# A change to a kernel

A Trainium2 kernel in Tile. Each change is traced through the code before it is run; then its result is given, and at the end why.

## The inputs

From the reference program:

~~~python
D_MODEL = 1024
BATCH = 1
SEQ = 256
DEPTH = 2
D_FF = 2816
DN_HEADS = 4
DN_HEAD_DIM = 128
DN_KEY_DIM = DN_HEADS * DN_HEAD_DIM
DN_VAL_DIM = DN_HEADS * DN_HEAD_DIM
DN_CONV = 4
DN_CHUNK = 64
CV_CHANNELS = 512
CV_KERNEL = 31
MLA_HEADS = 4
MLA_Q_LORA = 384
MLA_KV_LORA = 256
MLA_NOPE = 128
MLA_ROPE = 64
MLA_V = 128
ATTN_BLOCK = 128
ROPE_THETA = 10000.0
N_BRANCHES = 3
DEEPNORM_ALPHA = (2 * DEPTH) ** 0.25
DEEPNORM_BETA = (8 * DEPTH) ** -0.25
NORM_EPS = 1e-5
IN_SIZES = (DN_KEY_DIM, DN_KEY_DIM, DN_VAL_DIM, DN_VAL_DIM, DN_HEADS, DN_HEADS,
            2 * CV_CHANNELS, MLA_Q_LORA, MLA_KV_LORA, MLA_ROPE, N_BRANCHES * D_MODEL)
D_IN = sum(IN_SIZES)
DEPTH_2 = 1
D_MIX = D_MODEL
D_LRU = D_MIX // 2
D_ATTN = D_MIX - D_LRU
N_LRU_BLOCKS = 8
LRU_BLOCK = D_LRU // N_LRU_BLOCKS
CONV_WIDTH = 4
LRU_C = 8.0
N_HEADS = 8
HEAD_DIM = D_ATTN // N_HEADS
MOBA_BLOCK = 256
MOBA_TOPK = 3
Q_CHUNK = 32
REL_BUCKETS = 32
REL_MAX_DIST = 128
N_GROUPS = 4
EXPERTS_PER_GROUP = 8
def setup_inputs(seed=0):
    out = dict(first_inputs(seed))
    for name, value in second_inputs(seed + 1).items():
        if name != "x":
            out[name + "_2"] = value
    return out
def setup_inputs(seed=0):
    import zlib
    import numpy as np
    out = dict(_drawn_inputs(seed))
    spreads = {}
    factors = {'b_gate': 8.0,
     'dn_a_log': 3.704,
     'dn_norm_w': 27.286,
     'cv_glu_b': 8.0,
     'cv_dw_b': 8.0,
     'cv_ln_g': 8.0,
     'cv_ln_b': 8.0,
     'cv_b_pw2': 8.0,
     'mla_q_norm_w': 8.0,
     'mla_kv_norm_w': 8.0,
     'b_ada_2': 3.498,
     'conv_b_2': 6.182,
     'w_gate_a_2': 2.793,
     'b_gate_a_2': 55.992,
     'b_gate_x_2': 8.0,
     'norm_lru_g_2': 8.0,
     'norm_attn_g_2': 8.0,
     'ln1_b_2': 2.717,
     'b_router_group_2': 56.506,
     'b_router_expert_2': 54.953,
     'ln2_b_2': 2.76}
    for name, (base, spread) in spreads.items():
        noise = np.random.default_rng([zlib.crc32(name.encode()), seed]).standard_normal(out[name].shape)
        drawn = base * np.exp(spread * noise) if base else spread * noise
        out[name] = jnp.asarray(drawn.astype(out[name].dtype))
    for name, factor in factors.items():
        out[name] = (out[name] * factor).astype(out[name].dtype)
    return out
~~~

## The kernel

This version passes the check below. Parts that the changes do not touch are left out, as marked.

~~~python
import numpy as np
from contextlib import ExitStack
import concourse.bass as bass
import concourse.tile as tile
from concourse import mybir
F32 = mybir.dt.float32
F32R = mybir.dt.float32r
I32 = mybir.dt.int32
AF = mybir.ActivationFunctionType
OP = mybir.AluOpType
AX = mybir.AxisListType
PSUM = bass.MemoryType.PSUM
UNIT = 1024
# ... lines 14 to 18 left out
        self.units = []
# ... lines 20 to 29 left out
def rows(w, k):
# ... lines 31 to 40 left out
    tiles = [[rows(w, k)[:, c:c + 128] for k in range(nk)] for c in cols]
# ... lines 42 to 52 left out
    tiles = lambda c0, n: [c0 + 128 * i for i in range(n)]
# ... lines 54 to 79 left out
    ], axis=1)
# ... lines 81 to 99 left out
    before = np.zeros((128, 240))
# ... lines 101 to 109 left out
V_OWN, V_BEF, V_TAP, V_INV, N_CONV = 0, 240, 480, 720, 976
M_ID, M_UP, M_LOW, M_LEV, M_NEG, M_LEV_T, N_CONST = 0, 1, 2, 3, 10, 11, 12 * 128
# ... lines 112 to 125 left out
def moe_units(lay, p):
    router = np.concatenate([p["w_router_group_2"], p["w_router_expert_2"]], axis=1)
    lay.add([rows(router, k) for k in range(8)])
    for e in range(32):
        w1, w3, w2 = p["w1_2"][e], p["w3_2"][e], p["w2_2"][e]
# ... lines 131 to 141 left out
    ], axis=1)
# ... lines 143 to 155 left out
        self.tiles = tiles
# ... lines 157 to 162 left out
class K:
    def __init__(self, ctx, tc, ap):
        self.tc, self.nc, self.ap = tc, tc.nc, ap
        nc = self.nc
        P = lambda name, bufs, **k: ctx.enter_context(tc.tile_pool(name=name, bufs=bufs, **k))
        self.const = P("const", 1)
# ... lines 169 to 182 left out
        self.sums = P("sums", 4, space=PSUM)
# ... lines 184 to 189 left out
        self.cm = self.const.tile([128, N_CONST], F32, name="cm")
        nc.sync.dma_start(self.cm[:, :128], ap["consts"][:, :128])
        self.ident = self.mask(M_ID)
# ... lines 193 to 201 left out
    def later(self):
        ins = self.nc.sync.dma_start(self.cm[:, 128:], self.ap["consts"][:, 128:])
        self.after(ins, self.fetched)
        self.cv = self.const.tile([128, 1024], F32, name="cv", tag="cv", bufs=1)[:, :N_CONV]
# ... lines 206 to 209 left out
    def ta(self, name, dt=F32):
        return self.pa.tile([128, 512], dt, name=name, tag="pa")
    def t2(self, name, dt=F32):
        return self.pb.tile([128, 512], dt, name=name, tag="pb")
# ... lines 214 to 221 left out
    def unit(self, n=UNIT, where="w", gain=None, behind=None):
# ... lines 223 to 225 left out
        ins = nc.sync.dma_start(raw[:, :n], self.ap["wpk"][u][:, :n])
# ... lines 227 to 236 left out
        if where == "w":
            wh = self.wh_p.tile([128, UNIT], F32R, name="wh")
            wl = self.wl_p.tile([128, UNIT], F32R, name="wl")
        elif where == "g":
            w = self.gt.tile([128, 2, UNIT], F32R, name="wg", tag="gate")
            wh, wl = w[:, 0], w[:, 1]
        else:
            wh, wl = (self.bt.tile([128, UNIT], F32R, name=n, tag=n) for n in ("bh", "bl"))
        hi, lo = self.split(wh[:, :n], wl[:, :n], raw[:, :n], gain)
        last = self.hold.pop() if where == "w" and self.hold else None
        for ins, other in zip((hi, lo), last or ()):
            self.after(ins, other)
        return wh, wl
    def after(self, ins, other):
        self.tc.add_manual_dep(ins.ins, other.ins.name,
                               mybir.DependencyInfo(mybir.DependencyClass.NoSync, mybir.DependencyReason.DATA),
                               reason="order")
    def mm3(self, out, a, b, start, stop, skip=False):
        nc = self.nc
        (ah, al), (bh, bl) = a, b
        nc.tensor.matmul(out, ah, bh, start=start, stop=False, skip_group_check=skip)
        nc.tensor.matmul(out, ah, bl, start=False, stop=False, skip_group_check=skip)
        return nc.tensor.matmul(out, al, bh, start=False, stop=stop, skip_group_check=skip)
# ... lines 260 to 265 left out
    def warm(self, n, behind, *operands, tag="tr"):
        p = self.bank(tag)
        for _ in range(n):
            ins = self.nc.tensor.matmul(p, *operands, start=True, stop=True)
            self.after(ins, behind)
            behind = ins
# ... lines 272 to 276 left out
    def gen_a(self, xT, ncol, use, tag="gu", nk=8):
        xh, xl = xT
        nc = self.nc
        if nk == 8:
            for c in range(0, ncol, 2):
                s = self.ta("both").rearrange("p (j t) -> p j t", j=2)
                for j in range(2):
                    wh, wl = self.unit()
                    p = self.bank(tag)
                    for k in range(8):
                        ks = slice(128 * k, 128 * k + 128)
# ... lines 288 to 296 left out
        for c in range(0, ncol, 2):
            p = self.bank(tag).rearrange("p (j t) -> p j t", j=2)
            for j in range(2):
                if (c + j) % per == 0:
                    wh, wl = self.unit(min(per, ncol - c - j) * nk * 128)
# ... lines 302 to 309 left out
    def gen_b(self, xT, n, use, tag="gu", nk=8, where="w"):
        xh, xl = xT
        per = UNIT // n
        units = []
        for t in range(2):
            p = self.bank(tag)
            ts = slice(128 * t, 128 * t + 128)
            for k in range(nk):
                if t == 0 and k % per == 0:
                    units.append(self.unit(min(per, nk - k) * n, where[len(units) % len(where)]))
                wh, wl = units[k // per]
# ... lines 321 to 326 left out
    def residual(self, acc, xT, t):
        ts = slice(128 * t, 128 * t + 128)
# ... lines 329 to 333 left out
    def out_b(self, xT, acc, nk=8, pat="wwgwbwwg"):
        xh, xl = xT
        units = [self.unit(where=pat[k]) for k in range(nk)]
        for t in range(2):
            ts = slice(128 * t, 128 * t + 128)
            for k in range(nk):
                wh, wl = units[k]
# ... lines 341 to 344 left out
    def ffn(self, xT, coef, part, feed=None, rows=None):
        nc, nch = self.nc, 11
        xh, xl = xT
        acc = self.acc_banks()
        units = {}
# ... lines 350 to 358 left out
        def products(g, c, t, ds):
            for d in ds:
                wh, wl = units[c][d // 2]
                s = slice(512 * (d % 2), 512 * (d % 2) + 512)
                ts = slice(128 * t, 128 * t + 128)
                ins = self.mm3(g, (xh[:, d, ts], xl[:, d, ts]), (wh[:, s], wl[:, s]), d == 0, d == 7, bool(feed))
            return ins
        def gu(c, t, *prev):
# ... lines 367 to 389 left out
        def down(c, t):
            hh, hl = hid.pop((c, t))
            for half in range(2):
                for k in range(2):
                    wh, wl = units[c][4 + k]
                    s = slice(512 * half, 512 * half + 512)
                    ks = slice(128 * k, 128 * k + 128)
# ... lines 397 to 400 left out
        if feed:
# ... lines 402 to 407 left out
            gs = [self.bank("gu") for _ in range(2)]
# ... lines 409 to 449 left out
    def rsqrt(self, out, in_, add, mul=1.0):
        nc, n = self.nc, in_.shape[-1]
        v = self.sm(n, "rsv")
        nc.vector.tensor_scalar(v, in_, mul, add, op0=OP.mult, op1=OP.add)
# ... lines 454 to 460 left out
    def stats(self, src, eps, behind=None):
# ... lines 462 to 471 left out
    def norm_out(self, accs, eps, gb):
        nc = self.nc
        o = [self.gt.tile([128, 2, 1024], F32, name="o", tag="gate")[:, 0] for _ in range(2)]
        st, ins = [], None
        for acc in accs:
            mu, rs = self.stats(acc, eps, ins)
            shift = self.sm(1, "shift")
            ins = nc.vector.scalar_tensor_tensor(shift, mu, -1.0, rs, op0=OP.mult, op1=OP.mult)
            st.append((mu, rs, shift))
        for t, (acc, (mu, rs, shift), m) in enumerate(zip(accs, st, (512, 768))):
# ... lines 482 to 484 left out
            ins = nc.gpsimd.tensor_tensor(out=o[t][:, s], in0=o[t][:, s], in1=gb[1][:, s], op=OP.add)
# ... lines 486 to 493 left out
    def layer_norm(self, acc, eps, ln, row, xT, store=False):
# ... lines 495 to 497 left out
        for t in range(2):
            mu, rs = self.stats(acc[t], eps)
            for k in range(2):
# ... lines 501 to 504 left out
                trs, ends = self.transpose_split(n, xT, 4 * k, t)
# ... lines 506 to 516 left out
        for tr in self.turns:
            self.after(tr, ins)
        self.turns = []
    def transpose_split(self, src, xT, d0, t):
        p = self.bank("tr")
        trs = self.transposes(p, [src[:, 128 * j:128 * j + 128] for j in range(4)])
        ts = slice(128 * t, 128 * t + 128)
# ... lines 524 to 576 left out
        st.half = self.const.tile([128, 28], F32, name="half", tag="half", bufs=1)
# ... lines 578 to 591 left out
        acc = self.acc_banks()
# ... lines 593 to 607 left out
    def latents(self, st):
# ... lines 609 to 615 left out
        def use_c(t, p):
            ss = self.sm(3, "ss")
            jq = self.t2("jq")
# ... lines 619 to 622 left out
            s2 = self.sm(2, "s2")
# ... lines 624 to 634 left out
            ts = slice(128 * t, 128 * t + 128)
# ... lines 636 to 647 left out
    def qkv(self, st):
        nc = self.nc
        st.ch = {}
        C = lambda i: st.cols[:, i:i + 1]
# ... lines 652 to 668 left out
    def delta(self, st):
# ... lines 670 to 723 left out
        for t in range(2):
            ts = slice(128 * t, 128 * t + 128)
# ... lines 726 to 729 left out
            E, ET = self.ta("E"), self.ta("ET")
# ... lines 731 to 752 left out
            X, XT = self.ta("X"), self.ta("XT")
# ... lines 754 to 782 left out
            R = self.ta("R")
# ... lines 784 to 803 left out
            if t == 0:
# ... lines 805 to 810 left out
                for h in range(4):
                    nc.scalar.activation(kd[:, H[h]], pk[:, H[h]], AF.Copy, scale=ed[:, h:h + 1])
# ... lines 813 to 815 left out
                S = self.ta("S")
                nc.scalar.activation(S, pS, AF.Copy)
            else:
                pqs = self.bank("acc")
                for h in range(4):
                    nc.tensor.matmul(pqs[:, H[h]], ch["q", h][:, ts], S[:, H[h]], start=h == 0, stop=True, skip_group_check=True)
                for h in range(4):
                    nc.vector.scalar_tensor_tensor(o[:, H[h]], pqs[:, H[h]], c1(eg, h), o[:, H[h]], op0=OP.mult, op1=OP.add)
            st.o.append(o)
            yield
    def delta_out(self, st):
        nc = self.nc
        st.yT = self.new_bT()
        for t in range(2):
            o = st.o[t]
            ss = self.sm(4, "sso")
            jq = self.t2("jq")
            for h in range(4):
                hs = slice(128 * h, 128 * h + 128)
                nc.scalar.activation(jq[:, hs], o[:, hs], AF.Square, accum_out=ss[:, h:h + 1])
# ... lines 836 to 847 left out
    def others(self, st):
        nc, xT, row = self.nc, st.xT, st.row
        C = lambda i: st.cols[:, i:i + 1]
# ... lines 851 to 853 left out
        for m0, m1 in ((0, 128), (128, 240)):
            p = self.bank("tr")
            nc.tensor.matmul(p[:m1 - m0], self.cv[:31, V_TAP + m0:V_TAP + m1], tap[:31], start=True, stop=True)
            u = self.t2("U")
            nc.scalar.activation(u[:m1 - m0], p[:m1 - m0], AF.Copy)
            U.append(u)
        hc = [self.t2("hc") for _ in range(2)]
        def use_glu(c, p):
            i = c // 2
            sg = self.t1("sgl")
            nc.scalar.activation(sg, p[:, 1], AF.Tanh, scale=0.5, bias=st.half[:, i:i + 1])
# ... lines 865 to 869 left out
        def conv():
            ht, kk, ns = [], [], []
            for t in range(2):
                pt = self.bank("tr")
# ... lines 874 to 876 left out
                ht.append(h)
            yield
            def forward(t):
                for u, (m0, m1) in zip(U, ((0, 128), (128, 240))):
                    p = self.bank("tr")
                    n = m1 - m0
                    nc.tensor.matmul(p[:n], self.cv[:, V_OWN + m0:V_OWN + m1], ht[t], start=True, stop=t == 0)
                    if t:
                        nc.tensor.matmul(p[:n], self.cv[:, V_BEF + m0:V_BEF + m1], ht[0], start=False, stop=True)
# ... lines 886 to 889 left out
                    kk.append(q)
            def inverse(t):
                pt = self.bank("tr")
                nc.tensor.matmul(pt, self.cv[:, V_INV:V_INV + 128], kk[2 * t], start=True, stop=False)
                nc.tensor.matmul(pt, self.cv[:113, V_INV + 128:V_INV + 256], kk[2 * t + 1][:113], start=False, stop=True)
# ... lines 895 to 901 left out
                nc.vector.tensor_scalar(n, pt, mv[:, :1], rs, op0=OP.subtract, op1=OP.mult)
                ns.append(n)
            def turn(t):
                pt = self.bank("tr")
                self.transposes(pt, [ns[t][:, 128 * i:128 * i + 128] for i in range(4)])
                ts = slice(128 * t, 128 * t + 128)
                for i in range(4):
                    nc.scalar.activation(yc[i // 2].rearrange("p (j t) -> p j t", j=2)[:, i % 2, ts],
                                         pt[:, 128 * i:128 * i + 128], AF.Silu, scale=C(C_LNG + i), bias=C(C_LNB + i))
# ... lines 911 to 922 left out
        def gate(b):
            g = st.gate[b] = self.gt.tile([128, 8, 256], F32, name="gate", tag="gate")
            def f(c, p):
                for j in range(2):
                    i = 4 + 8 * b + c + j
                    nc.scalar.activation(g[:, c + j], p[:, j], AF.Tanh, scale=0.5, bias=st.half[:, i:i + 1])
# ... lines 929 to 936 left out
        def use_qr(t, p):
# ... lines 938 to 946 left out
            for dst, a, b, op in ((o5[:, :, :32], x1, x2, OP.subtract), (o5[:, :, 32:], x2, x1, OP.add)):
# ... lines 948 to 952 left out
            pt = self.bank("tr")
            self.transposes(pt, [ro[:, 128 * j:128 * j + 128] for j in range(4)])
            ts = slice(128 * t, 128 * t + 128)
            for j, dst in enumerate((qrT, krT)):
                nc.scalar.activation(dst.rearrange("p (j t) -> p j t", j=2)[:, :, ts],
                                     pt[:, 256 * j:256 * j + 256].rearrange("p (j t) -> p j t", j=2), AF.Copy)
        yield from self.gen_b(st.cq, 256, use_qr, nk=3)
# ... lines 960 to 965 left out
        yield from self.gen_a(st.cq, 4, keep(qn), nk=3)
        yield from self.gen_a(st.ckv, 4, keep(kn), nk=2)
        def use_v(t, p):
            v = self.t2("vv")
            nc.scalar.activation(v, p, AF.Copy)
            vv.append(v)
        yield from self.gen_b(st.ckv, 512, use_v, nk=2)
# ... lines 973 to 976 left out
        g2 = gate(2)
        oT = self.new_bT()
        yield from self.attention(st, qn, kn, vv, qrT, krT, oT, g2)
        yield from g2
# ... lines 981 to 983 left out
        yield from self.gen_a(oT, 8, first, nk=4)
# ... lines 985 to 990 left out
        yield from self.gen_a(ycT, 8, second, nk=4)
        st.z = []
        def use_z(t, p):
# ... lines 994 to 998 left out
            st.z.append(z)
        yield from self.gen_b(xT, 512, use_z)
        yield from gate(0)
    def attention(self, st, qn, kn, vv, qrT, krT, oT, between):
        nc = self.nc
        sc = 192.0 ** -0.5
        neg = self.mask(M_NEG)
        for i in range(2):
# ... lines 1007 to 1011 left out
            banks = [self.bank("tr") for _ in range(nk)]
            P = [self.t2("P") for _ in range(nk)]
            sv, pv = [], []
            for h in range(4):
                s = banks[h * nk // 4][:, (h * w) % 512:(h * w) % 512 + w]
                sv.append(s)
                pv.append(P[h * nk // 4][:, (h * w) % 512:(h * w) % 512 + w])
# ... lines 1019 to 1021 left out
            for b, bk in enumerate(banks):
                v = bk.rearrange("p (h k) -> p h k", h=n)
                nc.vector.tensor_add(v[:, :, w - 128:], v[:, :, w - 128:], neg[:, None, :].to_broadcast([128, n, 128]))
                nc.vector.tensor_reduce(m[:, n * b:n * b + n], v, axis=AX.X, op=OP.max)
            nc.vector.tensor_scalar_mul(nm, m, -sc)
            for h in range(4):
                nc.scalar.activation(pv[h], sv[h], AF.Exp, scale=sc, bias=nm[:, h:h + 1], accum_out=sums[:, h:h + 1])
# ... lines 1029 to 1034 left out
            for kt in range(nk):
                pp = self.bank("tr")
# ... lines 1037 to 1039 left out
                PT.append(t)
            po = self.bank("tr")
# ... lines 1042 to 1065 left out
    def ada(self, part):
        nc = self.nc
        if part == 0:
            self.mod2 = self.const.tile([128, 2, 48], F32, name="mod2")
        if part == 3:
            cols = self.cols2 = self.const.tile([128, N_COLS2], F32, name="cols2", tag="cols", bufs=1)
            nc.sync.dma_start(cols, self.ap["mix2cols"])
            self.lam = self.const.tile([128, 12], F32, name="lam")
# ... lines 1074 to 1078 left out
        c = [self.ta("c") for _ in range(2)]
# ... lines 1080 to 1082 left out
        for i in range(12):
            j = 12 * part + i
            for k in range(2):
                raw = self.ta("ada")
                nc.sync.dma_start(raw, self.ap["wada"][j][:, 512 * k:512 * k + 512])
                ins = nc.vector.scalar_tensor_tensor(raw, raw, 1.0, c[k], op0=OP.mult, op1=OP.mult,
                                                     accum_out=self.mod2[:, k, j:j + 1])
                self.after(ins, self.behind)
# ... lines 1091 to 1102 left out
    def mod_rows(self, js, g=None, behind=None):
        nc = self.nc
        if g is None:
            g = self.gt.tile([128, 8, 256], F32, name="mrow", tag="gate").rearrange("p a b -> p (a b)")
        out = []
        for n, j in enumerate(js):
            for half in range(2):
                p = self.bank("tr")
                for i in range(4):
                    col = self.mod[:, 8 * j + 4 * half + i:8 * j + 4 * half + i + 1]
                    ins = nc.tensor.matmul(p[:, 128 * i:128 * i + 128], col.to_broadcast([128, 128]), self.ident,
                                           start=True, stop=True)
                    if behind:
                        self.after(ins, behind)
                nc.scalar.activation(g[:, 1024 * n + 512 * half:1024 * n + 512 * half + 512], p, AF.Copy)
            out.append(g[:, 1024 * n:1024 * n + 1024])
        return out
    def norm_mod(self, src, eps, gb, h, js, xT, rows=None, ready=None):
        nc = self.nc
        sc, sh = (self.mod[:, 8 * j:8 * j + 8] for j in js)
        half = [slice(512 * k, 512 * k + 512) for k in range(2)]
        lows = []
        def back(t):
            ts = slice(128 * t, 128 * t + 128)
            for x, r in zip(xT, rows[t]):
# ... lines 1128 to 1138 stand in the diff
            s1, s2, w = self.sm(2, "s1"), self.sm(2, "s2"), self.sm(6, "w")
            for s, xk, k in zip(half, x, range(2)):
                n = self.t2("n")
                nc.vector.scalar_tensor_tensor(n, xk, mu, gb[0][:, s], op0=OP.subtract, op1=OP.mult)
                nc.vector.scalar_tensor_tensor(h[t][:, s], n, rs, gb[1][:, s], op0=OP.mult, op1=OP.add,
                                               accum_out=s1[:, k:k + 1])
# ... lines 1145 to 1163 stand in the diff
                nc.scalar.activation(v, h[t][:, s], AF.Identity, bias=w[:, 3:4], scale=w[:, 2:3])
                p = self.bank("tr")
                trs = self.transposes(p, [v[:, 128 * j:128 * j + 128] for j in range(4)])
                u = self.t2("u").rearrange("p (d t) -> p d t", d=4)
# ... lines 1168 to 1182 stand in the diff
            if t and not rows:
# ... lines 1184 to 1189 stand in the diff
        cols = self.cols2
        C = lambda i: cols[:, i:i + 1]
        flat = lambda p: p.rearrange("p j t -> p (j t)")
        sp, hb = self.lam[:, :4], self.lam[:, 4:]
        vv = []
        def use_v(t, p):
            v = self.t2("vv")
            nc.scalar.activation(v, p, AF.Copy)
            vv.append(v)
        gv = self.gen_b(xT, 512, use_v, where="ppqq")
        self.warm(4, next(gv), self.ident, self.cm[:, :512])
# ... lines 1201 to 1203 left out
        g1, = self.mod_rows((2,))
        bias = self.gt.tile([128, 8, 2, 128], F32, name="bias", tag="gate")
        nc.sync.dma_start(bias.rearrange("p a b c -> p (a b c)"), self.ap["relbias"])
        nc.vector.tensor_add(bias[:, :, 1], bias[:, :, 1], self.mask(M_NEG)[:, None, :].to_broadcast([128, 8, 128]))
# ... lines 1208 to 1212 left out
        def use_k(c, p):
            for j in range(2):
                t = self.ta("kz")
# ... lines 1216 to 1221 left out
        def use_x(c, p):
# ... lines 1223 to 1230 left out
            xc.append(o)
        la, gi = [], []
        def gates():
# ... lines 1234 to 1236 left out
            wg = [self.ta("wg") for _ in range(2)]
            for k in range(2):
                nc.scalar.activation(wg[k], raw[:, 512 * k:512 * k + 512], AF.Copy)
            for c in range(0, 4, 2):
                yield
                for k, lst in enumerate((la, gi)):
                    p = self.bank("gu")
                    o = self.ta("rg")
                    for j in range(2):
# ... lines 1246 to 1248 left out
                        nc.scalar.activation(o[:, js], p[:, js], AF.Tanh, bias=hb[:, 4 * k + c + j:4 * k + c + j + 1], scale=0.5)
                        if k == 0:
                            nc.vector.tensor_scalar(o[:, js], o[:, js], 1.0, sp[:, c + j:c + j + 1], op0=OP.add, op1=OP.mult)
                    lst.append(o)
            yield
        hs = []
        def lru():
            aa2, ah = [], []
            for i in range(2):
                th, a2, a = self.ta("th"), self.ta("a2"), self.ta("a")
                nc.scalar.activation(th, la[i], AF.Tanh)
                nc.scalar.activation(a2, la[i], AF.Exp, scale=2.0)
# ... lines 1261 to 1264 left out
                aa2.append(a2)
                ah.append(a)
            for i in range(2):
                nc.scalar.activation(aa2[i], aa2[i], AF.Sqrt)
            for i in range(2):
                nc.vector.tensor_mul(gi[i], gi[i], aa2[i])
                hl = self.ta("hl")
# ... lines 1272 to 1274 left out
                hs.append(hl)
        mT, aT = self.new_bT(), self.new_bT()
        rs, ra = self.sm(2, "rs4"), self.sm(2, "ra")
        def attention(i):
# ... lines 1279 to 1284 left out
            for hg in range(2):
                Ps = [self.t2("P") for _ in range(nk)]
                for b in range(nk):
                    bk = self.bank("acc" if i else "tr")
# ... lines 1289 to 1293 left out
                    bsl = bias[:, h0:h0 + n, 2 - nk:].rearrange("p h b k -> p h (b k)")
                    nc.vector.scalar_tensor_tensor(v3(Ps[b]), v3(bk), 0.125, bsl, op0=OP.mult, op1=OP.add)
                    nc.vector.tensor_reduce(nm[:, h0:h0 + n], v3(Ps[b]), axis=AX.X, op=OP.max, negate=True)
                for m in range(4):
                    hh = 4 * hg + m
                    Ph = Ps[m * nk // 4][:, (m * w) % 512:(m * w) % 512 + w]
                    nc.scalar.activation(Ph, Ph, AF.Exp, bias=nm[:, hh:hh + 1], accum_out=sums[:, hh:hh + 1])
                    sv.append(Ph)
                yield
            for hg in range(2):
                for kt in range(nk):
                    pp = self.bank("tr")
# ... lines 1306 to 1308 left out
            po = self.bank("tr")
# ... lines 1310 to 1318 left out
            ss, jq = self.sm(1, "ssa"), self.t2("jq")
            nc.scalar.activation(jq, o, AF.Square, accum_out=ss)
# ... lines 1321 to 1324 left out
        def use_y(c, p):
            if c:
                ys.append(flat(p))
            else:
                g = self.t2("gel")
                nc.scalar.activation(g, flat(p), AF.Copy)
                ys.append(g)
        def joined():
            for i, src in enumerate(ys):
# ... lines 1334 to 1339 left out
                nc.scalar.activation(sq, hs[i], AF.Square)
                sqs.append(sq)
# ... lines 1342 to 1346 left out
        lru()
        next(y)
        joined()
        acc, units, part = {}, [self.unit(where=w, gain=C(D_NA + i)) for i, w in enumerate("wwww")], {}
        units += [self.unit(where=w, gain=C(D_NL + i)) for i, w in enumerate("wwpp")]
# ... lines 1352 to 1362 stand in the diff
            nc.vector.scalar_tensor_tensor(r, p, n[:, t:t + 1], g1[:, s], op0=OP.mult, op1=OP.mult)
            return r
        half = [slice(512 * k, 512 * k + 512) for k in range(2)]
        def attended(t):
            for k, p in enumerate(out(aT, t, range(4))):
# ... lines 1368 to 1371 left out
        pn = self.bank("gu")
        for t in range(2):
            for j in range(2):
                nc.tensor.matmul(pn[:, t:t + 1], sqs[0][:, 256 * j + 128 * t:256 * j + 128 * t + 128], self.ones,
                                 start=j == 0, stop=j == 1)
        self.rsqrt(rs, pn[:, :2], 1e-5, 1.0 / 512)
        acc[0] = out(mT, 0, range(4, 8))
        def res(t, q):
# ... lines 1380 to 1386 stand in the diff
        return res
    def cuts(self, tile):
        at = 0
        def cut(p, n):
            nonlocal at
# ... lines 1392 to 1394 left out
    def router(self, xT, late):
# ... lines 1396 to 1400 left out
        nc.vector.tensor_add(fold, self.ident[:72, :36], self.ident[:72, 36:72])
# ... lines 1402 to 1407 left out
        wide = lambda a, n: a.to_broadcast([128, 2, n])
# ... lines 1409 to 1411 left out
        wx = self.wh_p.tile([128, UNIT], F32R, name="wh")[:, :576].rearrange("p (k n) -> p k n", k=8)
        r3 = raw[:, :288].rearrange("p (k n) -> p k n", k=8)
        nc.scalar.activation(wx[:, :, :36], r3, AF.Copy)
        self.after(nc.vector.tensor_sub(wx[:, :, 36:], r3, wx[:, :, :36].bitcast(F32)), self.squares)
        p = self.bank("gu")[:72, :256]
# ... lines 1417 to 1419 left out
        lt = self.t1("lt")
        self.behind = nc.scalar.activation(lt[:72], p, AF.Identity, bias=rb[:72, :1])
        L = self.bank("gu")[:, :72].rearrange("p (t n) -> p t n", t=2)
        for t in range(2):
            self.logits = nc.tensor.matmul(L[:, t], lt[:72, 128 * t:128 * t + 128], fold, start=True, stop=True)
        groups = new(4)
# ... lines 1426 to 1432 stand in the diff
            m, hot, place = new(1), new(n), new(1)
            nc.vector.tensor_reduce(m, x, axis=AX.X, op=OP.max)
            nc.vector.tensor_tensor(out=hot, in0=x, in1=wide(m, n), op=OP.is_equal)
            nc.vector.tensor_tensor(out=hot, in0=hot, in1=down[:, :, :n], op=OP.mult)
            nc.vector.tensor_reduce(place, hot, axis=AX.X, op=OP.max)
            nc.vector.tensor_tensor(out=hot, in0=hot, in1=wide(place, n), op=OP.is_equal)
            return m, hot
        mg, hg = best(g4, 4)
        E = new(32)
# ... lines 1442 to 1444 left out
            nc.vector.tensor_tensor(out=E[:, t].rearrange("p (g e) -> p g e", g=4),
                                    in0=e32[:, t].rearrange("p (g e) -> p g e", g=4),
                                    in1=hg[:, t].unsqueeze(2).to_broadcast([128, 4, 8]), op=OP.add)
        m1, A = best(E, 32)
        nc.vector.scalar_tensor_tensor(E, A, 4.0 * NEG, E, op0=OP.mult, op1=OP.add)
# ... lines 1450 to 1461 stand in the diff
            nc.vector.tensor_tensor(out=H, in0=B, in1=wide(w2, 32), op=OP.mult)
            nc.vector.tensor_add(G, G, H)
            gx = mo.tile([128, 2, 64], F32R, name="gx")
            self.split(gx[:, :, :32], gx[:, :, 32:], G)
            return gx
        return A, B, weights
    def moe(self, xT, rows, late, h):
        nc, tc = self.nc, self.tc
        self.stage.close()
        mo = self.mo = self.stage.enter_context(tc.tile_pool(name="mo", bufs=1))
        pool_ps = self.psums
        pool_ps.close()
        self.ps = pool_ps.enter_context(tc.tile_pool(name="ps1", bufs=1, space=PSUM))
        acc = self.opened
# ... lines 1476 to 1481 left out
        cut = self.cuts(self.wl_p.tile([128, UNIT], F32R, name="wl"))
        before, ones, er, C, M, C2, act, before2, hot = (
            cut(p, n) for p, n in ((128, 128), (128, 128), (32, 32), (128, 66), (128, 128), (128, 128), (64, 4), (32, 64), (64, 136)))
# ... lines 1485 to 1489 left out
        nc.vector.memset(one_f, 1.0)
        for ins in (nc.vector.tensor_sub(before, self.mask(M_UP), self.ident),
                    nc.vector.tensor_scalar(ones, self.ident, 0.0, 1.0, op0=OP.mult, op1=OP.add),
                    nc.vector.tensor_scalar_mul(zeros, self.ident, 0.0),
                    nc.vector.tensor_copy(er, ef),
# ... lines 1495 to 1501 stand in the diff
        nc.scalar.activation(M[:, :, 32:], M[:, :, :32].bitcast(F32), AF.Copy)
        for t in range(2):
            nc.vector.tensor_tensor_scan(C[:, t, 1:], one_f, M[:, t, :32].bitcast(F32), 0.0, op0=OP.mult, op1=OP.add)
        mm = nc.tensor.matmul
        upto = self.bank("gu")[:1, :32]
        for t in range(2):
            mm(upto, ones[:, :1], C[:, t, 1:], start=t == 0, stop=t == 1)
        pe = self.bank("gu")[:64, :4]
# ... lines 1510 to 1513 left out
            mm(pe[:, 2:], C2[:, t], ones[:, :2], start=t == 0, stop=t == 1)
        base = self.bank("tr")[:, :64].rearrange("p (t e) -> p t e", t=2)
        for t in range(2):
            mm(base[:, t], before, M[:, t, :32], start=True, stop=False)
            if t:
# ... lines 1519 to 1529 stand in the diff
        raw_tiles = [self.raw_p.tile([128, UNIT], F32, name="raw") for _ in range(3)]
        held = [mo.tile([128, UNIT], F32, name="held%d" % n) for n in range(4)]
        for _ in range(2):
            more = self.gt.tile([128, 2, 1024], F32, name="raw", tag="gate")
            raw_tiles += [more[:, i] for i in range(2)]
# ... lines 1535 to 1544 left out
        def parts(raw, q, behind=(), to=None):
            if to:
                wh, wl = to
            elif q < 2:
                wh, wl = ahead[q]
            elif q < 4:
                wh, wl = new_w()
            else:
                wh, wl = (self.bt.tile([128, UNIT], F32R, name=n, tag=n) for n in ("bh", "bl"))
            hi = nc.scalar.activation(wh, raw, AF.Copy)
            lo = nc.vector.tensor_sub(wl, raw, wh.bitcast(F32))
            for ins, other in zip((hi, lo), behind):
                self.after(ins, other)
            return wh, wl
        def load(e, q):
            return parts(fetch(e, q), q)
        new_w = lambda: (self.wh_p.tile([128, UNIT], F32R, name="wh"), self.wl_p.tile([128, UNIT], F32R, name="wl"))
# ... lines 1562 to 1564 left out
        e = entry(opens, 0)
        early = [fetch(e, q) for q in range(4)]
        st, end, t1, t2, act2 = S[:, 0:1], S[:, 1:2], S[:, 4:8], S[:, 8:12], S[:, 12:16]
# ... lines 1568 to 1572 left out
        rank = self.bank("gu")
        nc.scalar.activation(before2.rearrange("p (a b) -> p a b", a=2), before[:32, None, :32].bitcast(F32).to_broadcast([32, 2, 32]), AF.Copy)
        self.warm(2, mm(rank[:64, :4], before2, act[:32], start=True, stop=True), *idle)
        key = S[:, 16:20]
        nc.vector.scalar_tensor_tensor(key, act.bitcast(F32), 64.0, rank[:64, :4], op0=OP.mult, op1=OP.subtract)
        nc.vector.tensor_tensor(out=hot[:, :, :32], in0=key.unsqueeze(2).to_broadcast([64, 4, 32]),
                                in1=self.down[:64, None, :].to_broadcast([64, 4, 32]), op=OP.is_equal)
        pl = self.bank("gu")[:32, :132]
        mm(pl[:, :128].rearrange("p (c j) -> p c j", c=4), er, hot[:32, :, :32], start=True, stop=True)
        self.warm(2, mm(pl[:, 128:], ones[:32, :32], act[:32], start=True, stop=True), *idle)
        pos = mo.tile([128, 2, 2], F32, name="pos")
        P = self.wl_p.tile([128, UNIT], F32R, name="wl").rearrange("p (t r) -> p t r", t=2)
        jk = self.t1("jk")
        for t in range(2):
            for i, X in enumerate((A, B)):
                nc.vector.scalar_tensor_tensor(jk[:, :32], base[:, t], 1.0, X[:, t], op0=OP.mult, op1=OP.mult,
                                               accum_out=pos[:, t, i:i + 1])
        def place(s, behind=None):
            nonlocal placed
            for t in range(2):
                ins = nc.vector.tensor_scalar(P[:, t, s], iota[:, s], pos[:, t, 0:1], None, op0=OP.is_equal)
                if behind:
                    self.after(ins, behind)
                placed = nc.vector.scalar_tensor_tensor(P[:, t, s], iota[:, s], pos[:, t, 1:2], P[:, t, s].bitcast(F32),
                                                        op0=OP.is_equal, op1=OP.add)
        placed = None
# ... lines 1599 to 1606 left out
        nc.vector.tensor_reduce(R[:, :, 33], six, axis=AX.X, op=OP.max)
# ... lines 1608 to 1614 left out
        listed = nc.vector.tensor_copy(table, R[:, :, :32])
        place(slice(256, 512), listed)
        def gather(xs, s, per, bank):
            n = s.stop - s.start
            for k in range(0, 8, per):
                for i in range(2):
                    p = bank()[:, :per * n].rearrange("p (d r) -> p d r", d=per)
                    for d in range(per):
                        for t in range(2):
                            mm(p[:, d], rows[t][i][:, 128 * (k + d):128 * (k + d) + 128], P[:, t, s], start=t == 0, stop=t == 1)
# ... lines 1625 to 1631 left out
        nc.vector.tensor_reduce(R[:, :, 32], R[:, :, :32], axis=AX.X, op=OP.max)
# ... lines 1633 to 1636 left out
        tags = iter(("tr", "gu") * 4)
# ... lines 1638 to 1641 left out
        PT = mo.tile([128, 4, 256], F32R, name="PT")
        def gates():
            self.after(nc.vector.tensor_scalar(t1, lo[:64], 129.0, end, op0=OP.add, op1=OP.is_le), placed)
            nc.vector.tensor_scalar(t2, lo[:64], 128.0, st, op0=OP.add, op1=OP.is_ge)
            nc.vector.tensor_mul(t1, t1, t2)
# ... lines 1647 to 1653 stand in the diff
            self.after(nc.vector.tensor_scalar(mask, iota[:64], st, None, op0=OP.is_ge), placed)
            nc.vector.scalar_tensor_tensor(mask, iota[:64], end, mask, op0=OP.is_lt, op1=OP.mult)
            pg = self.bank("tr")[:64]
            for t in range(2):
                mm(pg, gx[:, t], P[:, t], start=t == 0, stop=t == 1)
            mine = self.wh_p.tile([128, UNIT], F32R, name="wh")[:64]
            nc.vector.tensor_mul(mine[:, :512], mask, pg)
            yield
            pi = self.bank("tr")[:, :136]
# ... lines 1663 to 1666 left out
            for c in range(0, 4, 2):
                p = self.bank("tr")
# ... lines 1669 to 1673 left out
        def turn(h, tag="tr"):
# ... lines 1675 to 1677 left out
            split.append(self.split(hh, hl, p[:, :256]))
            return hh, hl
        split = []
        def down(w, hT, y):
            for half in range(2):
                s = slice(512 * half, 512 * half + 512)
                for k in range(2):
                    ks = slice(128 * k, 128 * k + 128)
                    self.mm3(y[half], (hT[0][:, ks], hT[1][:, ks]), (w[k][0][:, s], w[k][1][:, s]), False, k == 1, True)
        def finish(c, y):
            for half in range(2):
                s = slice(512 * half, 512 * half + 512)
                nc.vector.tensor_mul(yg[:, s], y[half], g2[:, s])
# ... lines 1691 to 1704 left out
        def gu(g, c, w, ds):
            for d in ds:
                s = slice(512 * (d % 2), 512 * (d % 2) + 512)
                i = self.mm3(g, (chunks[c][0][:, d], chunks[c][1][:, d]), (w[d // 2][0][:, s], w[d // 2][1][:, s]),
# ... lines 1709 to 1718 left out
        def first(e, follow, fill):
            g = self.bank("gu")
            for d in range(8):
                if d == 4:
                    next_two(follow)
                gu(g, 0, early, (d,))
# ... lines 1725 to 1730 left out
        def item(c, j, e, prev, follow, y):
            w = ahead + [load(e, q) for q in (2, 3)]
            wd = kept if c and j == 1 else [load(prev, q) for q in (4, 5)]
            g = one("gu")
            hT = then(gu(g, c, w, range(4)), h)
            next_two(follow)
            i = gu(g, c, w, range(4, 8))
# ... lines 1738 to 1740 left out
        def edge(c, e, follow, y):
            g = one("gu")
            hT = then(gu(g, c, ahead, range(2)), h)
            i = gu(g, c, ahead, range(2, 4))
            w = ahead + [parts(held[q - 2], q, split[-1]) for q in (2, 3)]
            wd = [parts(held[q - 2], q, split[-1]) for q in (4, 5)]
            if c < 3:
                g2 = one("tr")
                with tc.issue_after(i.ins):
                    i = gu(g2, c + 1, w, range(4))
            with tc.issue_after(i.ins):
                i = gu(g, c, w, range(4, 8))
# ... lines 1753 to 1762 left out
            hT = turn(h2, "gu")
            i = gu(g2, c + 1, w, range(4, 5))
# ... lines 1765 to 1767 left out
            gu(g2, c + 1, w, range(5, 8))
            finish(c, y)
            hidden(h, g2, c + 1, 0)
        flat = table.rearrange("p c j -> p (c j)")
        rest = gather(x1, slice(256, 512), 2, lambda: self.bank(next(tags)))
        tags = iter(("tr", "tr", "gu") * 6)
# ... lines 1774 to 1779 left out
        ps = self.ps = pool_ps.enter_context(tc.tile_pool(name="ps2", bufs=1, space=PSUM))
        parts_yg = self.gt.tile([128, 2, 1024], F32R, name="parts", tag="gate")
        parts_yg = [parts_yg[:, i] for i in range(2)]
        for c in range(4):
            y = [ps.tile([128, 512], F32, name="y", tag="y", bufs=2) for _ in range(2)]
# ... lines 1785 to 1804 left out
    def opening(self, h):
        def ready(t):
            if t == 0:
                self.opened = self.acc_banks()
            return self.seed(self.opened[t], [h[t][:, 512 * k:512 * k + 512] for k in range(2)])
        return ready
def body(ctx, tc, ap):
# ... lines 1812 to 1822 left out
    rows = None
    for l in range(2):
        acc = k.ffn(xT, c1, 2 * l, feed() if l == 0 else None, rows)
        xT = k.new_xT()
        rows = k.layer_norm(acc, e1, "ln1", l, xT, True)
        acc = k.mixer1(l, xT, c1, rows)
        xT = k.new_xT()
        rows = k.layer_norm(acc, e1, "ln2", l, xT)
        acc = k.ffn(xT, c1, 2 * l + 1, None, rows)
        if l == 0:
            xT = k.new_xT()
            rows = k.layer_norm(acc, e1, "ln3", l, xT)
# ... lines 1835 to 1843 left out
    rows = [[k.bt.tile([128, 1024], F32R, name=n, tag=n) for n in ("bh", "bl")] for _ in range(2)]
    late = k.norm_mod(res, e2, k.norm_rows("ln4", 0), h, (4, 3), xT, rows, k.opening(h))
    for _ in range(2):
        next(late)
    acc = k.moe(xT, rows, late, h)
# ... lines 1849 to 1863 left out
    half = 32
# ... lines 1865 to 1897 left out
~~~

## The check

Each version is built for the chip and then run in the instruction-level simulator with its race detector on. The run must end, and the outputs must be finite and agree with the reference within bounds. A version can fail by a data race, a semaphore race, a deadlock, NaN or inf, wrong values, a read of memory that it has not written, or a refusal by the build. The simulator fills memory that was never written with NaN and refuses most reads of bytes that still belong to an earlier tile. Tile gives a tile its slot at its first write; tiles of one tag take their slots in the order in which the code first writes them, while other ready work may be reordered; a deadlock over slots is found when the kernel is built. The race detector takes semaphore waits and drains, with what follows from them, as order. Queue order serves between TensorE's matmuls and transposes, except in the row-tile case below; on another engine it does not order a compute instruction's write after an earlier compute instruction's read, whatever the distance. It also counts as data races, when nothing orders them, two engines on one PSUM bank and 32-partition quadrant, reads included; two matmuls from different row tiles of one tiling mode into one bank and quadrant; and two Pool instructions in which different Q7 cores both read or both write the same 16 partitions, the cores being counted from each operand's start partition. A wait on an engine's compute instruction covers its earlier compute instructions. Most reads of SBUF or PSUM bytes last written under another tensor's name are refused, padding included.

## Change 1, to the kernel above

~~~diff
--- before.py
+++ after.py
@@ -1128,11 +1128,8 @@
                 for s, k in zip(half, range(2)):
                     p = self.bank("tr")
                     for tr in self.transposes(p, [x[:, 4 * k + j, ts].bitcast(F32) for j in range(4)]):
-                        if t:
-                            self.after(tr, self.logits)
-                    ins = nc.scalar.activation(r[:, s], p, AF.Copy)
-                    if t == 0:
-                        self.after(ins, square)
+                        self.after(tr, self.logits)
+                    nc.scalar.activation(r[:, s], p, AF.Copy)
         for t in range(2):
             x = [src(t, k) for k in range(2)]
             mu, rs = self.stats(x, eps)
@@ -1145,19 +1142,23 @@
             if ready and t:
                 ready(0)
             mean = nc.vector.tensor_scalar(w[:, 0:1], s1[:, 0:1], s1[:, 1:2], -1.0 / 32768, op0=OP.add, op1=OP.mult)
-            jq, j2 = self.t2("jq"), self.t2("jq")
-            square = nc.scalar.activation(jq, h[t][:, half[0]], AF.Square, bias=w[:, 0:1], scale=1.0 / 32, accum_out=s2[:, 0:1])
-            nc.vector.tensor_scalar_mul(w[:, 4:5], w[:, 0:1], 32.0)
-            nc.vector.tensor_scalar(j2, h[t][:, half[1]], w[:, 4:5], None, op0=OP.add)
-            self.squares = nc.vector.scalar_tensor_tensor(j2, j2, 1.0 / 1024, j2, op0=OP.mult, op1=OP.mult,
-                                                       accum_out=s2[:, 1:2])
-            for ins in lows:
-                self.after(ins, self.squares)
+            jq = self.t2("jq")
+            for s, k in zip(half, range(2)):
+                if t and k:
+                    j2 = self.t2("jq")
+                    nc.vector.tensor_scalar_mul(w[:, 4:5], w[:, 0:1], 32.0)
+                    nc.vector.tensor_scalar(j2, h[t][:, s], w[:, 4:5], None, op0=OP.add)
+                    self.squares = nc.vector.scalar_tensor_tensor(j2, j2, 1.0 / 1024, j2, op0=OP.mult, op1=OP.mult,
+                                                                  accum_out=s2[:, k:k + 1])
+                else:
+                    square = nc.scalar.activation(jq, h[t][:, s], AF.Square, bias=w[:, 0:1], scale=1.0 / 32,
+                                                  accum_out=s2[:, k:k + 1])
+            if t:
+                for ins in lows:
+                    self.after(ins, self.squares)
             nc.vector.tensor_scalar(w[:, 1:2], s2[:, 0:1], s2[:, 1:2], 1e-5, op0=OP.add, op1=OP.add)
             nc.gpsimd.tensor_tensor(out=w[:, 2:3], in0=w[:, 1:2], in1=self.mhalf[:, :1], op=OP.pow)
             nc.vector.tensor_scalar(w[:, 3:4], w[:, 0:1], w[:, 2:3], 32.0, op0=OP.mult, op1=OP.mult)
-            if t and rows:
-                back(0)
             ts = slice(128 * t, 128 * t + 128)
             for s, k in zip(half, range(2)):
                 v = self.t2("v")
@@ -1168,15 +1169,13 @@
                 for j in range(4):
                     d = 4 * k + j
                     pj = p[:, 128 * j:128 * j + 128]
-                    if j < 2 and (t or not rows):
+                    if k if rows and t == 0 else j < 2:
                         nc.vector.tensor_scalar(u[:, j], pj, sc[:, d:d + 1], sh[:, d:d + 1], op0=OP.mult, op1=OP.add)
                     else:
                         nc.scalar.activation(u[:, j], pj, AF.Identity, bias=sh[:, d:d + 1], scale=sc[:, d:d + 1])
                 ends = self.split(xT[0][:, 4 * k:4 * k + 4, ts], xT[1][:, 4 * k:4 * k + 4, ts], u)
                 if rows and t == 0:
                     lows.append(ends[1])
-                    if k:
-                        self.warm(2, trs[-1], self.ident, self.cm[:, :512], tag="gu")
             if ready and t:
                 for ins in ready(1):
                     self.after(ins, ends[0])
@@ -1184,6 +1183,7 @@
                 self.hold = [ends] * 2 + [None] * 2
             yield
         if rows:
+            back(0)
             back(1)
     def mixer2(self, xT, h, ln):
         nc = self.nc
@@ -1352,11 +1352,11 @@
         def out(x, t, ks):
             ts = slice(128 * t, 128 * t + 128)
             acc = [self.bank("acc") for _ in range(2)]
-            for half in range(2):
-                for k in ks:
-                    wh, wl = units[k]
-                    s = slice(512 * half, 512 * half + 512)
-                    self.product = self.mm3(acc[half], (x[0][:, k % 4, ts], x[1][:, k % 4, ts]), (wh[:, s], wl[:, s]), k == ks[0], k == ks[-1])
+            order = [(k, half) for k in ks for half in range(2)] if t == 0 else [(k, half) for half in range(2) for k in ks]
+            for k, half in order:
+                wh, wl = units[k]
+                s = slice(512 * half, 512 * half + 512)
+                self.mm3(acc[half], (x[0][:, k % 4, ts], x[1][:, k % 4, ts]), (wh[:, s], wl[:, s]), k == ks[0], k == ks[-1])
             return acc
         def gated(p, t, n, s):
             r = self.ta("r")
@@ -1380,7 +1380,6 @@
             if t and q == 0:
                 attended(1)
                 acc[1] = out(mT, 1, range(4, 8))
-                self.warm(3, self.product, self.ident, self.cm[:, :512], tag="gu")
             r = gated(acc[t][q], t, rs, half[q])
             nc.vector.tensor_add(r, r, part[t, q])
             return r
@@ -1426,7 +1425,6 @@
         nc.scalar.activation(groups, L[:, :, :4], AF.Copy)
         for _ in late:
             pass
-        self.g2, = self.mod_rows((5,), self.const.tile([128, 1024], F32, name="g2", tag="cv", bufs=1), self.logits)
         g4, e32 = L[:, :, :4], L[:, :, 4:]
         down = self.down[:, None, :].to_broadcast([128, 2, 32])
         def best(x, n):
@@ -1450,12 +1448,12 @@
         m2, B = best(E, 32)
         def weights(behind):
             dg, gs, d, w1, w2, G, H = new(4), new(1), new(1), new(1), new(1), new(32), new(32)
-            self.after(nc.vector.tensor_tensor(out=dg, in0=groups, in1=wide(mg, 4), op=OP.subtract), behind)
+            self.after(nc.vector.tensor_tensor(out=dg, in0=groups, in1=wide(mg, 4), op=OP.subtract), behind[0])
             nc.scalar.activation(dg, dg, AF.Exp)
-            nc.vector.tensor_reduce(gs, dg, axis=AX.X, op=OP.add)
-            self.after(nc.vector.tensor_sub(d, m2, m1), behind)
+            self.after(nc.vector.tensor_reduce(gs, dg, axis=AX.X, op=OP.add), behind[1])
+            self.after(nc.vector.tensor_sub(d, m2, m1), behind[0])
             nc.scalar.activation(d, d, AF.Exp)
-            nc.vector.scalar_tensor_tensor(w1, d, 1.0, gs, op0=OP.add, op1=OP.mult)
+            self.after(nc.vector.scalar_tensor_tensor(w1, d, 1.0, gs, op0=OP.add, op1=OP.mult), behind[1])
             nc.vector.reciprocal(w1, w1)
             nc.vector.tensor_mul(w2, w1, d)
             nc.vector.tensor_tensor(out=G, in0=A, in1=wide(w1, 32), op=OP.mult)
@@ -1495,7 +1493,6 @@
                     nc.vector.tensor_scalar_mul(C[:, :, :1], self.ident[:, :2].unsqueeze(2), 0.0)):
             self.after(ins, self.squares)
         A, B, weights = self.router(xT, late)
-        g2 = self.g2
         idle = self.ident_r, xT[0][:, :2]
         dup = lambda a: a.unsqueeze(2).to_broadcast([128, 2, 2, 32])
         nc.vector.tensor_tensor(out=M.rearrange("p t (d e) -> p t d e", d=2)[:, :, 0], in0=A, in1=B, op=OP.add)
@@ -1519,11 +1516,12 @@
                 mm(base[:, t], ones, M[:, 0, :32], start=False, stop=False)
             for u in range(2):
                 mm(base[:, t], ones, C[:, u, :32], start=False, stop=u == 1)
+        g2, = self.mod_rows((5,), self.const.tile([128, 1024], F32, name="g2", tag="cv", bufs=1), self.logits)
         none = mo.tile([1, 34], F32, name="none")
         nc.vector.scalar_tensor_tensor(none[:, :32], upto, 0.0, one_f[:1], op0=OP.is_equal, op1=OP.mult,
                                        accum_out=none[:, 32:33])
         opens = mo.tile([1, 1], I32, name="opens")
-        nc.vector.tensor_scalar_mul(opens, none[:, 32:33], 6.0)
+        opened = nc.vector.tensor_scalar_mul(opens, none[:, 32:33], 6.0)
         u0 = self.next_unit
         raws = 0
         h = self.t1("h")
@@ -1647,7 +1645,7 @@
             nc.vector.tensor_scalar(t2, key, 64.0, None, op0=OP.is_lt)
             nc.vector.tensor_tensor(out=hot[:, :, 32:], in0=t1.unsqueeze(2).to_broadcast([64, 4, 2]),
                                     in1=t2.unsqueeze(2).to_broadcast([64, 4, 2]), op=OP.mult)
-            gx = weights(placed)
+            gx = weights((opened, listed))
             for _ in range(4):
                 yield
             mask = own[:64, 0]
~~~

### Trace

1. The diff, hunk by hunk.
- H1 `back`: all transposes, now also for t = 0, go after `self.logits`. The copy into `r[:, s]` loses its edge to `square`. Touches the "tr" banks and `rows` (tags "bh", "bl").
- H2 `norm_mod` squares: t = 0 uses ScalarE for both halves into one `jq`. t = 1 uses ScalarE for k = 0 and VectorE for k = 1. `self.squares` is set only at t = 1. `back(0)` leaves the loop. Touches tag "pb", `s2`, `w`.
- H3: new engine choice for `u[:, j]`. One `warm` on "gu" is removed.
- H4: `back(0)` is traced after the last `yield`, before `back(1)`.
- H5 `out`: k-major order for t = 0 over two "acc" banks. `self.product` is dropped.
- H6: the `warm(3, self.product, ...)` is removed.
- H7, H9, H10: `mod_rows((5,))` into tag "cv" moves from `router` to `moe`, after the `base` matmuls.
- H8, H10, H11: `weights` takes `(opened, listed)` in place of `placed`.

2. H1 and H4: is `self.logits` defined when `back(0)` is traced? `body` calls `next(late)` twice, which stops at the yield of t = 0 and then of t = 1. `router` sets `self.logits` in `for t in range(2)`, and only afterwards runs `for _ in late: pass`. Both `back` calls are therefore traced after the name exists. The readers of `rows[t][i]` are the `gather` matmuls, traced later in `moe`, so the write still precedes the read. `square` was used only by the removed edge.

3. H1: can the edge to `self.logits` close a slot cycle? `back(0)` takes 2 (x) × 2 (k) = 4 "tr" tiles and `back(1)` takes 4 more. They are written in code order after the "tr" tiles of t = 1. `logits` needs the "gu" tiles `p` and `L`, `xT`, `wx` and `lt`. None of these waits on a `back` bank or on `rows`. Each `back` bank is freed by its own ScalarE copy into `r`. The `rows` tiles were created in `body` in the order bh, bl of t = 0, then of t = 1, and they are still first written in that order. Both pairs are live together up to `gather`, as before. Later "bh"/"bl" tiles in `parts` come after them in code order. The lifetimes of `rows[0]` only start later, which shortens the slot use.

4. H2, values. At t = 0, k = 0 and k = 1: `Square` with `scale=1/32` and `bias=w[:,0:1]` = −sum/32768 gives ((h − mean)/32)² = (h − mean)²/1024, where mean = sum/1024. The results accumulate into `s2[:,0:1]` and `s2[:,1:2]`. At t = 1, k = 1 the old VectorE lines run: `w[:,4:5]` = −mean, then j2²/1024. Both columns of `s2` are written on each trip before `s2[:,0:1], s2[:,1:2]` are added. `jq` is written twice by ScalarE at t = 0 and never read. Tile tracks write-after-write on a tile, so the second activation is ordered behind the first.

5. H2, edges. `lows` is empty at t = 0, so `if t:` drops nothing. At t = 1 `self.squares` is the k = 1 instruction, the same one as before. Its users in `router` and `moe` are traced after the second `next(late)`. In the `mixer2` call, without `rows`, t = 1 also sets it. Delaying `lows` keeps the two `u` tiles of t = 0 alive until `squares`. The "pb" tiles written before `squares` at t = 1 are n, n, jq, j2, unchanged. Trip t = 0 takes one "pb" tile fewer, so slot pressure does not rise.

6. H3. The condition parses as `k if (rows and t == 0) else j < 2`.
- rows, t = 0, k = 0: four ScalarE activations on one "tr" bank.
- rows, t = 0, k = 1: four VectorE `tensor_scalar` on another bank.
- Otherwise: j < 2 on VectorE and j ≥ 2 on ScalarE, which is what the old condition gave for `t or not rows`.

The new VectorE form has one PSUM tensor input and two SBUF pointer scalars of one dtype from `self.mod`. It computes `pj*sc + sh`, equal to the activation's scale and bias. The Trainium skill page "PSUM — Partial Sum Buffer" allows VectorE one tensor input from PSUM and warns against two engines on one bank and quadrant. At t = 0 each bank has a single reading engine.

7. H5: do interleaved groups clear each other's written-bits? With t = 0 and ks = 0..3 the order is (0,0), (0,1), (1,0), (1,1), …, (3,1). `start` is true at (0,0) on `acc[0]` and at (0,1) on `acc[1]`, and `stop` at (3,0) and (3,1). The same PSUM page says that a first matmul clears bits only in its own 2 KiB bank. `acc[0]` and `acc[1]` are separate live tiles, each taking 512 fp32 columns, so each is a whole bank. For ks = 4..7, `ks[0]` = 4 and `ks[-1]` = 7 behave alike, with `k % 4` = 0..3. For t = 1 the order is the old one. Slots: `acc[1]` is now first written at (0,1), before `acc[0]` finishes. Both were live together before, since `out` returns both. All of `units[k]` are created ahead of `out`, so no weight slot waits on these banks.

8. Removed warms (H3, H6). Each took one "gu" tile that nobody read. No manual edge outside `warm` puts anything behind them. `self.product` has no other printed user, and `trs` stays assigned.

9. H7/H10: does the moved `mod_rows` deadlock on "tr"? `base` holds one "tr" slot from its first matmul until the `pos` instructions read it. `mod_rows` then takes two "tr" tiles, half 0 and half 1. Each is freed by its ScalarE copy into `g2`, which needs only the "cv" slot, and `cv`'s printed readers are in `others`. Even with one "tr" slot, `pos` needs `base`, A, B and `jk`, none of which needs `g2`. The lines of `self.bank` with the slot count are left out. The removed-and-kept code already takes "tr" tiles one after another in the same pool. `g2` is first read in `finish`, traced much later. In `edge`, `g2 = one("tr")` is a local name. `L` sits in "gu", untouched by this move.

10. H8: can the new edges form a cycle? `dg` and `d` go after `opened`, and `gs` and `w1` go after `listed`. All are VectorE instructions. `opened` depends on `upto`, that is on C, M, A and B. `listed` copies `R` into `table`. `weights` is traced inside `gates()`, after both, and `gx` feeds only `pg`, so neither target depends on it. Both names are assigned in `moe` before `gates` is defined. Losing the edge to `placed` removes an ordering only. `groups`, `mg`, `m1`, `m2`, A and B are tile data with tracked dependencies. `pg` still depends on `P` through its operand. The lines of `new` are left out.

11. Weighing. No printed line shows a read before its write, a shared bank between open groups, or a cycle of edges. The remaining risks, in rank, are a slot cycle on "tr" from the moved `mod_rows` and `back(0)`, then a check on the interleaved groups. The riskiest new access is the interleaved accumulation in `out`, closed by `acc = [self.bank("acc") for _ in range(2)]`. The forecast is a pass.

Verdict before the run: it passes the check (chance of passing: 82 in 100).

### Result

The version passed the check. It also gave the right result on a Trainium2 chip.

## Why change 1 passed

A near version deadlocked:

~~~text
DeadlockException: Deadlock detected!
Tile acc_13974 (needed by I-13978, InstActivation from kernel.py::515) is waiting for a slot of tag 'acc' (without tag= or offset=, a tile's tag is its name) of pool 'sums' (bufs=4); all of that tag's slots are held by acc_13892, acc_13893, acc_13924, acc_13925.
If the tiles on a line above must be live at the same time, raise bufs= for their tag or give some of them another tag.
  line 1893, in kernel: with tile.TileContext(nc) as tc:
~~~

From that version to this one:

~~~diff
--- before.py
+++ after.py
@@ -1166,12 +1166,10 @@
                 p = self.bank("tr")
                 trs = self.transposes(p, [v[:, 128 * j:128 * j + 128] for j in range(4)])
-                u = (self.ta if rows and k else self.t2)("u").rearrange("p (d t) -> p d t", d=4)
+                u = self.t2("u").rearrange("p (d t) -> p d t", d=4)
                 for j in range(4):
                     d = 4 * k + j
                     pj = p[:, 128 * j:128 * j + 128]
                     if k if rows and t == 0 else j < 2:
-                        ins = nc.vector.tensor_scalar(u[:, j], pj, sc[:, d:d + 1], sh[:, d:d + 1], op0=OP.mult, op1=OP.add)
-                        if rows and t == 0:
-                            lows.append(ins)
+                        nc.vector.tensor_scalar(u[:, j], pj, sc[:, d:d + 1], sh[:, d:d + 1], op0=OP.mult, op1=OP.add)
                     else:
                         nc.scalar.activation(u[:, j], pj, AF.Identity, bias=sh[:, d:d + 1], scale=sc[:, d:d + 1])
~~~

The weak place is `for ins in lows: self.after(ins, self.squares)`, which holds instructions of trip t = 0 behind one of trip t = 1. The change also opens a VectorE branch at t = 0, k = 1 whose `tensor_scalar` is the first write of `u`. The version holds because only `lows.append(ends[1])` fills the list, so `u` is written without waiting for `squares`.

The deciding rule is stated in the check, not in the Trainium skill: tiles of one tag are first written in code order.

The near version added `lows.append(ins)` and took that `u` from `self.ta`, tag "pa". Its first write waited for `squares`, which needs `h[1]` and so `res(1, q)`. There `gated` takes `r = self.ta("r")`, a later "pa" tile that must follow `u`. This closes a cycle.

The message names only a downstream waiter. With `r` unwritten the banks are not read, so all 4 "acc" slots stay held. The holders `acc_13892`, `acc_13893`, `acc_13924` and `acc_13925` are likely the two pairs from `attended(1)` and `acc[1] = out(mT, 1, range(4, 8))`. `acc_13974` is likely a bank of `self.opened`; the lines of `seed` are left out.

With `t2` and the append kept, the `n` tiles of t = 1 would likely close the same cycle (not run).

The trace in hindsight. The forecast was right. Step 5 came nearest to the real risk: it saw that `lows` keeps `u` alive until `squares`, but it tested only slot counts and not whether a delayed instruction is a tile's first write. Step 11 ranked "tr" cycles and the interleaved groups instead.

Step 6 is false in part: "At t = 0 each bank has a single reading engine" holds only with `rows`. Without them VectorE reads j = 0, 1 and ScalarE reads j = 2, 3 of one bank, as before the change.

Steps 5, 7, 9 and 10 rested on left-out lines (`split`, `stats`, the call without `rows`, `bank`, `new`). The result settles both doubts: no "tr" cycle arose and the interleaved groups passed the check.

To carry over. When a manual edge holds an instruction behind one of a later loop trip, check whether it is the first write of a tile. If so, check whether the later instruction needs a tile of the same tag that the code writes afterwards.
